# A change to a kernel

A Trainium2 kernel in Tile. Each change is traced through the code before it is run; then its result is given, and at the end why.

## The inputs

From the reference program:

~~~python
D_MODEL = 2048
BATCH = 1
SEQ = 256
DEPTH = 1
SB_HEADS = 8
SB_HEAD_DIM = 128
SB_WIDTH = SB_HEADS * SB_HEAD_DIM
Q_BLOCK = 128
S5_WIDTH = 1024
S5_GROUP = 16
S5_GROUPS = S5_WIDTH // S5_GROUP
S5_STATE = 64
ML_HEADS = 4
ML_HEAD_DIM = 256
ML_WIDTH = ML_HEADS * ML_HEAD_DIM
ML_CHUNK = 64
ML_CONV = 4
N_GROUPS = 4
EXPERTS_PER_GROUP = 8
N_EXPERTS = N_GROUPS * EXPERTS_PER_GROUP
TOP_K = 2
EXPERT_FF = 256
EPS = 1e-6
IN_SIZES = (SB_WIDTH, SB_WIDTH, SB_WIDTH,
            S5_WIDTH,
            ML_WIDTH, ML_WIDTH, ML_WIDTH, ML_WIDTH,
            ML_HEADS, ML_HEADS,
            D_MODEL, D_MODEL, D_MODEL)
IN_COLS = sum(IN_SIZES)
kernel_name = "hybrid_sb_s5_mlstm_hmoe_adaln"
~~~

The reference program's inputs, by name, type and shape:

~~~text
x: float32 [1, 256, 2048]
c: float32 [1, 2048]
norm_mix_g: float32 [1, 2048]
norm_moe_g: float32 [1, 2048]
final_g: float32 [2048]
w_ada: float32 [1, 2048, 12288]
b_ada: float32 [1, 12288]
w_in: float32 [1, 2048, 14344]
ml_conv: float32 [1, 4, 2048]
ml_i_bias: float32 [1, 4]
ml_f_bias: float32 [1, 4]
s5_lam_re: float32 [1, 64, 64]
s5_lam_im: float32 [1, 64, 64]
s5_log_dt: float32 [1, 64]
s5_b_re: float32 [1, 64, 64, 16]
s5_b_im: float32 [1, 64, 64, 16]
s5_c_re: float32 [1, 64, 16, 64]
s5_c_im: float32 [1, 64, 16, 64]
s5_d: float32 [1, 1024]
s5_w_glu: float32 [1, 1024, 1024]
p_sb: float32 [1, 1024, 2048]
p_s5: float32 [1, 1024, 2048]
p_ml: float32 [1, 1024, 2048]
w_out: float32 [1, 2048, 2048]
moe_w_group: float32 [1, 2048, 4]
moe_b_group: float32 [1, 4]
moe_w_router: float32 [1, 2048, 32]
moe_b_router: float32 [1, 32]
moe_w1: float32 [1, 32, 2048, 256]
moe_w3: float32 [1, 32, 2048, 256]
moe_w2: float32 [1, 32, 256, 2048]
~~~

## The kernel

This version passes the check below. Parts that the changes do not touch are left out, as marked.

~~~python
import math
from contextlib import ExitStack
import numpy as np
import concourse.bass as bass
import concourse.tile as tile
from concourse import mybir
from concourse._compat import with_exitstack
F32 = mybir.dt.float32
F32R = mybir.dt.float32r
I32 = mybir.dt.int32
AF = mybir.ActivationFunctionType
ALU = mybir.AluOpType
AX = mybir.AxisListType
PSUM = bass.MemoryType.PSUM
P = 128
D = 2048
T = 256
W = 1024
NE = 32
FF = 256
# ... lines 21 to 36 left out
def kernel_body(ctx: ExitStack, tc: tile.TileContext, A, out, dbg=None):
# ... lines 38 to 41 left out
    cp = pool("cp", bufs=1)
    st = pool("st", bufs=3)
    ps = pool("ps", bufs=4, space=PSUM)
    def psum(tag, name):
        return ps.tile([P, 512], F32, tag=tag, name=name)
    cst = cp.tile([P, CONST_COLS], F32, name="cst")
    nc.gpsimd.dma_start(out=cst, in_=A["consts"])
    ident = cst[:, 0:128]
# ... lines 50 to 52 left out
    ones = cst[:, 512:640]
    iota = cst[:, 640:768]
# ... lines 55 to 57 left out
    iota4 = cst[:, 1298:1302]
# ... lines 59 to 69 left out
    gmoe = cp.tile([P, 4, 4], F32, name="gmoe")
# ... lines 71 to 74 left out
    def load_raw(src_ap, shape, name, rp=None, bufs=None):
        raw = (rp or st).tile([P, 2048], F32, tag="raw", bufs=bufs, name=name)
        n = 1
        for s in shape:
            n *= s
        names = "abc"[:len(shape)]
        v = raw[:, :n]
        if len(shape) > 1:
            kw = {names[i]: shape[i] for i in range(len(shape))}
            v = v.rearrange(f"p ({' '.join(names)}) -> p {' '.join(names)}", **kw)
        nc.sync.dma_start(out=v, in_=src_ap)
        return v
    def split(src, shape, name):
        hi = st.tile([P, 1024], F32R, tag="hi", name=name + "h")
        lo = st.tile([P, 1024], F32R, tag="lo", name=name + "l")
        names = "abc"[:len(shape)]
        kw = {names[i]: shape[i] for i in range(len(shape))}
        hv, lv = hi, lo
        if len(shape) > 1:
            pat = f"p ({' '.join(names)}) -> p {' '.join(names)}"
            hv, lv = hi.rearrange(pat, **kw), lo.rearrange(pat, **kw)
        nc.scalar.copy(out=hv, in_=src)
        nc.vector.tensor_tensor(out=lv, in0=src, in1=hv.bitcast(F32), op=ALU.subtract)
        return hv, lv
    def wsplit(src_ap, name):
        raw = load_raw(src_ap, (4, 512), name)
        parts = [split(raw[:, 2 * h:2 * h + 2, :], (2, 512), f"{name}_{h}") for h in range(2)]
        return lambda kk: (parts[kk // 2][0][:, kk % 2], parts[kk // 2][1][:, kk % 2])
    def mm3(o, lhs, rhs, start, stop, **kw):
        nc.tensor.matmul(o, lhsT=lhs[0], rhs=rhs[0], start=start, stop=False, **kw)
        nc.tensor.matmul(o, lhsT=lhs[0], rhs=rhs[1], start=False, stop=False, **kw)
        nc.tensor.matmul(o, lhsT=lhs[1], rhs=rhs[0], start=False, stop=stop, **kw)
# ... lines 107 to 154 left out
    def transpose(o, i, n):
        nc.tensor.transpose(o, i, ident[:n, :n])
    def scoped(name, **kw):
        es = ExitStack()
        return es, es.enter_context(tc.tile_pool(name=name, bufs=1, reuse_waits="tile", **kw))
    dr = pool("dr", bufs=1, space=bass.MemoryType.DRAM)
# ... lines 161 to 163 left out
    modc = cp.tile([P, 6, 16], F32, name="modc")
    G1 = cp.tile([P, 16], F32, name="G1")
    def ada_cols(v, acc, ncols, kcols):
        pt = psum("ms", f"adac{v}_{kcols}")
# ... lines 168 to 187 left out
    def ada_rest():
        for v in (2, 3, 4, 5):
            for half in range(2):
                acc = pbp.tile([P, 1024], F32, tag="acc", bufs=1, name=f"accr{v}_{half}")
                for jr in range(4):
                    for kp in range(2):
                        c0 = v * D + 1024 * half
                        raw = load_raw(A["w_ada"][512 * jr:512 * jr + 512, c0:c0 + 1024]
# ... lines 196 to 211 left out
        for tt in range(2):
            junk = st.tile([P, D], F32, tag="raw", name=f"junk{tt}")
            nc.scalar.activation(junk, x_sb[:, tt, :], AF.Square, accum_out=ss[:, tt:tt + 1])
        nc.scalar.activation(rstd, ss, AF.Sqrt, bias=eps_t, scale=1.0 / D)
        nc.vector.reciprocal(rstd, rstd)
        for tt in range(2):
            nc.vector.tensor_scalar(x_sb[:, tt, :], x_sb[:, tt, :], rstd[:, tt:tt + 1], None, op0=ALU.mult)
    def hT_block(j):
        sl = slice(4 * j, 4 * j + 4)
# ... lines 221 to 223 left out
        for kp in range(2):
            pt = psum("ms", f"xT{j}_{kp}").rearrange("p (k t) -> p k t", k=2)
            for q in range(2):
                kk = 2 * kp + q
# ... lines 228 to 230 left out
            for q in range(2):
                kk = 2 * kp + q
                k = 4 * j + kk
                nc.scalar.activation(h[:, kk, :], pt[:, q, :], AF.Identity, bias=modc[:, 0, k:k + 1],
                                     scale=G1[:, k:k + 1])
        nc.scalar.copy(out=hT[0][:, sl, :], in_=h)
# ... lines 237 to 239 left out
    def s5_params():
# ... lines 241 to 254 left out
        V = nc.vector
        xr, xi = t32(), t32()
        V.tensor_tensor(out=v2(xr), in0=v2(lre), in1=dtb, op=ALU.mult)
        V.tensor_tensor(out=v2(xi), in0=v2(lim), in1=dtb, op=ALU.mult)
# ... lines 259 to 276 left out
        V.tensor_tensor(out=cm1, in0=sh, in1=sh, op=ALU.mult)
# ... lines 278 to 284 left out
        V.tensor_tensor(out=em, in0=em, in1=xc, op=ALU.mult)
        V.tensor_tensor(out=mk, in0=xc, in1=xr, op=ALU.is_equal)
        V.tensor_scalar(em2, er, 1.0, None, op0=ALU.subtract)
        V.tensor_tensor(out=em, in0=em, in1=em2, op=ALU.subtract)
        V.tensor_tensor(out=em, in0=em, in1=mk, op=ALU.mult)
        V.tensor_tensor(out=em, in0=em, in1=em2, op=ALU.add)
        nr, ni, lr = t32(), t32(), t32()
        V.tensor_tensor(out=nr, in0=em, in1=cm1, op=ALU.mult)
        V.tensor_tensor(out=nr, in0=nr, in1=em, op=ALU.add)
        V.tensor_tensor(out=nr, in0=nr, in1=cm1, op=ALU.add)
        V.tensor_tensor(out=ni, in0=er, in1=sn, op=ALU.mult)
        V.tensor_scalar(lr, cm1, 1.0, None, op0=ALU.add)
        V.tensor_tensor(out=lr, in0=lr, in1=er, op=ALU.mult)
        dn, t1, cr, ci = t32(), t32(), t32(), t32()
        V.tensor_tensor(out=dn, in0=lre, in1=lre, op=ALU.mult)
        V.tensor_tensor(out=t1, in0=lim, in1=lim, op=ALU.mult)
        V.tensor_tensor(out=dn, in0=dn, in1=t1, op=ALU.add)
        V.reciprocal(dn, dn)
        V.tensor_tensor(out=cr, in0=nr, in1=lre, op=ALU.mult)
        V.tensor_tensor(out=t1, in0=ni, in1=lim, op=ALU.mult)
        V.tensor_tensor(out=cr, in0=cr, in1=t1, op=ALU.add)
        V.tensor_tensor(out=cr, in0=cr, in1=dn, op=ALU.mult)
        V.tensor_tensor(out=ci, in0=ni, in1=lre, op=ALU.mult)
        V.tensor_tensor(out=t1, in0=nr, in1=lim, op=ALU.mult)
        V.tensor_tensor(out=ci, in0=ci, in1=t1, op=ALU.subtract)
        V.tensor_tensor(out=ci, in0=ci, in1=dn, op=ALU.mult)
        pt = psum("ms", "s5c")
# ... lines 312 to 319 left out
        V.tensor_copy(out=LI, in_=pt[:, 32:64])
        V.tensor_scalar(LIn, pt[:, 32:64], -1.0, None, op0=ALU.mult)
        V.tensor_copy(out=cf, in_=pt[:, 64:128].rearrange("p (r j) -> p r j", r=2))
# ... lines 323 to 334 left out
        for r, (a0, a1, op) in enumerate(((0, 1, ALU.subtract), (1, 0, ALU.add))):
            V.tensor_tensor(out=ta, in0=br, in1=cb(a0), op=ALU.mult)
            V.tensor_tensor(out=tb, in0=bi, in1=cb(a1), op=ALU.mult)
            for g in range(2):
                sl = slice(64 * g, 64 * g + 64)
# ... lines 340 to 352 left out
        for r, nm in enumerate(("s5_c_re", "s5_c_im")):
# ... lines 354 to 367 left out
        pt = psum("ms", "stgT")
        transpose(pt[:, :72], stg, 72)
        tapd = cp.tile([P, 72], F32, name="tapd")
        V.tensor_copy(out=tapd, in_=pt[:, :72])
        s5["tap"] = tapd[:, :64].rearrange("p (w c) -> p w c", w=4)
        s5["d"] = tapd[:, 64:72]
    def ev_copy(dst, c0, scale=None):
# ... lines 375 to 400 left out
    def s5_run():
# ... lines 402 to 405 left out
        V = nc.vector
        for tb in range(T // TB):
# ... lines 408 to 410 left out
            for r in range(2):
                for u4 in range(2):
                    bank = [psum("ms", f"bub{tb}_{r}_{u4}_{q}").rearrange("p (u t) -> p u t", u=4)
                            for q in range(4)]
                    for uu in range(4):
                        ut = 4 * u4 + uu
                        for q in range(4):
                            sl = slice(32 * q, 32 * q + 32)
# ... lines 419 to 423 left out
            for t in range(TB):
                cur = bu[:, :, :, t]
# ... lines 426 to 440 left out
            for u4 in range(2):
                pt = psum("ms", f"yc{tb}_{u4}").rearrange("p (u t) -> p u t", u=4)
                for uu in range(4):
                    ut = 4 * u4 + uu
                    for q in range(4):
                        sl = slice(32 * q, 32 * q + 32)
# ... lines 447 to 457 left out
        nc.scalar.copy(out=ygs[0], in_=yg)
        V.tensor_tensor(out=ygs[1], in0=yg, in1=ygs[0].bitcast(F32), op=ALU.subtract)
# ... lines 460 to 473 left out
    def gates_chunk():
# ... lines 475 to 479 left out
        wh = p1.tile([P, 16, 8], F32R, name="wifh")
        wl = p1.tile([P, 16, 8], F32R, name="wifl")
        nc.scalar.copy(out=wh, in_=wif)
        nc.vector.tensor_tensor(out=wl, in0=wif, in1=wh.bitcast(F32), op=ALU.subtract)
        bias8 = cp.tile([8, 1], F32, name="bias8")
        nc.gpsimd.dma_start(out=bias8[0:4], in_=A["ml_i_bias"].rearrange("(p o) -> p o", o=1))
        nc.gpsimd.dma_start(out=bias8[4:8], in_=A["ml_f_bias"].rearrange("(p o) -> p o", o=1))
        pt = psum("ms", "gif")
        for k in range(16):
            mm3(pt[:8, :T], (wh[:, k, :], wl[:, k, :]), (hT[0][:, k, :], hT[1][:, k, :]), k == 0, k == 15)
# ... lines 490 to 496 stand in the diff
        nc.scalar.activation(e4, f4, AF.Abs)
        nc.scalar.activation(e4, e4, AF.Exp, scale=-1.0)
        nc.scalar.activation(e4, e4, AF.Ln, bias=ones[:4, 0:1])
        V.scalar_tensor_tensor(f4, f4, 0.0, e4, op0=ALU.min, op1=ALU.subtract)
        on4 = cp.tile([4, T], F32, name="on4")
        nc.gpsimd.memset(on4, 1.0)
        V.tensor_tensor_scan(e4, on4, f4, 0.0, op0=ALU.mult, op1=ALU.add)
        F4 = e4
        a4 = i4
        V.tensor_tensor(out=a4, in0=i4, in1=F4, op=ALU.subtract)
        M4 = p1.tile([4, T], F32, name="M4")
        V.tensor_tensor_scan(M4, on4, a4, 0.0, op0=ALU.mult, op1=ALU.max)
        em4 = F4
        V.tensor_tensor(out=em4, in0=F4, in1=M4, op=ALU.add)
        nc.scalar.activation(em4, em4, AF.Exp, scale=-1.0)
# ... lines 512 to 515 left out
        V.tensor_copy(out=acol, in_=pa[:, :8].rearrange("p (s h) -> p s h", s=2))
# ... lines 517 to 524 left out
        V = nc.vector
# ... lines 526 to 532 left out
        nc.scalar.activation(E, E, AF.Exp, scale=-1.0)
# ... lines 534 to 544 left out
    def mlstm_out(h, hh, S, v_sb, o_sb, rec4, yd):
        V = nc.vector
        pn = psum("ms", f"num{h}").rearrange("p (v t) -> p v t", v=2)
        for vt in range(2):
            c0 = 256 * hh + 128 * vt
            for s in range(2):
                o, t0, t1 = SEG[s]
                nc.tensor.matmul(pn[:, vt, t0:t1], lhsT=v_sb[:, s, c0:c0 + 128], rhs=S[:, o:o + t1 - t0],
                                 start=(s == 0), stop=(s == 1))
        pr = psum("ms", f"rb{h}")
        nc.tensor.matmul(pr[:, :T], lhsT=sel4[:, h, :], rhs=rec4, start=True, stop=True)
        y = p1.tile([P, 2, T], F32, tag="mly", name=f"mly{h}")
# ... lines 557 to 563 stand in the diff
        nc.scalar.activation(r4, den_ps[:4, :T], AF.Abs)
        V.tensor_tensor(out=r4, in0=r4, in1=ml["em4"], op=ALU.max)
        V.reciprocal(r4, r4)
        return r4
    def sb_head(h, hh, qt, kt, v_sb, yd):
        V = nc.vector
        pz = psum("ms", f"z{h}")
        for s in range(2):
            o, t0, t1 = SEG[s]
            nc.tensor.matmul(pz[:, o:o + t1 - t0], lhsT=kt[:, hh, 128 * s:128 * s + 128], rhs=qt[:, hh, t0:t1],
# ... lines 574 to 577 left out
        nc.scalar.activation(l, l, AF.Exp, scale=-1.0)
        nc.scalar.activation(l, l, AF.Ln, bias=ones[:, 0:1])
        sp = p1.tile([P, 384], F32, tag="sbs", bufs=2, name=f"sbs{h}")
        V.scalar_tensor_tensor(sp, z, 0.0, l, op0=ALU.max, op1=ALU.add)
        V.scalar_tensor_tensor(l, z, 0.0, l, op0=ALU.min, op1=ALU.subtract)
        for o in (0, 256):
            V.tensor_tensor(out=sp[:, o:o + 128], in0=sp[:, o:o + 128], in1=lt, op=ALU.mult)
        pr = psum("ms", f"rest{h}")
        nc.tensor.matmul(pr[:, 0:256], lhsT=gt, rhs=sp[:, 0:256], start=True, stop=False)
        nc.tensor.matmul(pr[:, 128:256], lhsT=ones, rhs=sp[:, 256:384], start=False, stop=True)
        nc.tensor.matmul(pr[:, 256:384], lhsT=gt, rhs=sp[:, 256:384], start=True, stop=True)
        V.tensor_tensor(out=l, in0=l, in1=pr[:, :384], op=ALU.subtract)
        nc.scalar.activation(l, l, AF.Exp)
        for o in (0, 256):
            V.tensor_tensor(out=l[:, o:o + 128], in0=l[:, o:o + 128], in1=lt, op=ALU.mult)
        py = psum("ms", f"sy{h}")
        for s in range(2):
            o, t0, t1 = SEG[s]
            nc.tensor.matmul(py[:, t0:t1], lhsT=v_sb[:, s, 128 * hh:128 * hh + 128], rhs=l[:, o:o + t1 - t0],
# ... lines 597 to 603 stand in the diff
    mlq0 = {}
    def qk_tile(nm, i):
        mlq0[nm, i] = p1.tile([P, 4, T], F32, tag=f"{nm[-1]}{i}", name=f"{nm}{i}")
        return mlq0[nm, i]
    early = [ChanChunk(f"u{i}", rows4(w_in, COL["u"] + 512 * i), 16, hT, "mm", ev_copy(u_sb, 4 * i))
# ... lines 609 to 618 left out
    for _ in s5g:
# ... lines 620 to 648 left out
        for nm, t in (("mlq", mq), ("mlk", mk)):
# ... lines 650 to 655 left out
        for hh in range(2):
# ... lines 657 to 660 left out
        for hh in range(2):
            mlstm_out(2 * i + hh, hh, SS[hh], mv, mo, rec4, ymld)
    for i in range(2):
        sq, sk = qk_tile("sbq", i), qk_tile("sbk", i)
        for nm, t, sc in (("sbq", sq, 128.0 ** -0.5), ("sbk", sk, None)):
# ... lines 666 to 668 left out
        for hh in range(4):
# ... lines 670 to 679 left out
    def yload(nm, yd):
        y = ytiles(nm)
        raw = load_raw(yd, (8, T), nm + "r")
        nc.scalar.copy(out=y[0], in_=raw)
# ... lines 684 to 687 left out
        for c4 in range(4):
# ... lines 689 to 711 left out
    for _ in s5r:
# ... lines 713 to 716 left out
        for c4 in range(2):
# ... lines 718 to 720 left out
    for _ in adag:
# ... lines 722 to 724 left out
    mh = [cp.tile([P, 16, T], F32R, tag=f"H{i}", name=f"mh{i}") for i in range(2)]
    for c4 in range(4):
        sl = slice(4 * c4, 4 * c4 + 4)
        nc.scalar.copy(out=mh[0][:, sl, :], in_=mT[:, sl, :])
        nc.vector.tensor_tensor(out=mh[1][:, sl, :], in0=mT[:, sl, :], in1=mh[0][:, sl, :].bitcast(F32),
                                op=ALU.subtract)
# ... lines 731 to 762 stand in the diff
        nc.scalar.activation(r, r, AF.Sqrt, bias=eps_t, scale=1.0 / D)
# ... lines 764 to 812 stand in the diff
        mx = sm([P, 2], nm + "mx")
        V.tensor_reduce(out=mx, in_=src, axis=AX.X, op=ALU.max)
        oh = sm([P, 2, n], nm + "oh")
        mn = sm([P, 2], nm + "mn")
        V.tensor_tensor(out=oh, in0=src, in1=mx[:, :, None].to_broadcast([P, 2, n]), op=ALU.is_equal)
        V.scalar_tensor_tensor(oh, oh, -100.0, iot[:, None, :].to_broadcast([P, 2, n]), op0=ALU.mult, op1=ALU.add)
        V.tensor_reduce(out=mn, in_=oh, axis=AX.X, op=ALU.min)
        V.tensor_tensor(out=oh, in0=oh, in1=mn[:, :, None].to_broadcast([P, 2, n]), op=ALU.is_equal)
        return mx, oh
    gm, oh = first_max(G, 4, iota4, "g")
    prk = psum("ms", "rank")
# ... lines 824 to 849 stand in the diff
    gw = sm([P, 2], "gw")
    V.tensor_reduce(out=gw, in_=ex, axis=AX.X, op=ALU.add)
    V.reciprocal(gw, gw)
    eg4 = sm([P, 2, 8, 4], "eg4")
    V.tensor_tensor(out=eg4, in0=E.rearrange("p t g e -> p t e g"),
                    in1=oh[:, :, None, :].to_broadcast([P, 2, 8, 4]), op=ALU.mult)
    eg = sm([P, 2, 8], "eg")
    V.tensor_reduce(out=eg, in_=eg4, axis=AX.X, op=ALU.add)
# ... lines 858 to 862 left out
    V.tensor_tensor(out=dd, in0=v2, in1=v1, op=ALU.subtract)
    nc.scalar.activation(dd, dd, AF.Exp)
    w1t = sm([P, 2], "w1t")
    V.tensor_scalar(w1t, dd, 1.0, None, op0=ALU.add)
    V.reciprocal(w1t, w1t)
    V.tensor_tensor(out=w1t, in0=w1t, in1=gw, op=ALU.mult)
    V.tensor_tensor(out=dd, in0=dd, in1=w1t, op=ALU.mult)
    V.tensor_tensor(out=oh1, in0=oh1, in1=w1t[:, :, None].to_broadcast([P, 2, 8]), op=ALU.mult)
# ... lines 871 to 917 stand in the diff
        parts = [split(raw[:, :, 2 * h:2 * h + 2, :].rearrange("p w k f -> p k w f"), (2, 2, 256),
                       f"w13_{e}_{j}_{h}") for h in range(2)]
# ... lines 920 to 934 stand in the diff
        pt = psum("ms", f"hT{e}")
        for f in range(2):
            transpose(pt[:, 128 * f:128 * f + 128], s1[:, 128 * f:128 * f + 128], P)
        hh = [pd.tile([P, 2, 128], F32R, tag=f"hh{i}", bufs=2, name=f"hh{i}_{e}") for i in range(2)]
# ... lines 939 to 1053 stand in the diff
    s5_log_dt=(64,), s5_b_re=(64, 64, 16), s5_b_im=(64, 64, 16), s5_c_re=(64, 16, 64), s5_c_im=(64, 16, 64),
    s5_d=(W,), s5_w_glu=(W, W), p_sb=(W, D), p_s5=(W, D), p_ml=(W, D), w_out=(D, D), moe_w_group=(D, 4),
    moe_b_group=(4,), moe_w_router=(D, 32), moe_b_router=(32,), moe_w1=(NE, D, FF), moe_w3=(NE, D, FF),
    moe_w2=(NE, FF, D))
def kernel(**inputs):
    import concourse.bacc as bacc
# ... lines 1060 to 1072 left out
~~~

## The check

Each version is built for the chip and then run in the instruction-level simulator with its race detector on. The run must end, and the outputs must be finite and agree with the reference within bounds. A version can fail by a data race, a semaphore race, a deadlock, NaN or inf, wrong values, a read of memory that it has not written, or a refusal by the build. The simulator fills memory that was never written with NaN and refuses most reads of bytes that still belong to an earlier tile. Tile gives a tile its slot at its first write; tiles of one tag take their slots in the order in which the code first writes them, while other ready work may be reordered; a deadlock over slots is found when the kernel is built.

## Change 1, to the kernel above

~~~diff
--- before.py
+++ after.py
@@ -490,7 +490,7 @@
         g8 = p1.tile([8, T], F32, name="g8")
         nc.scalar.activation(g8, pt[:8, :T], AF.Identity, bias=bias8)
         f4 = p1.tile([4, T], F32, tag="f4", name="f4")
-        nc.sync.dma_start(out=f4, in_=g8[4:8, :])
+        nc.gpsimd.dma_start(out=f4, in_=g8[4:8, :])
         i4 = g8[0:4, :]
         V = nc.vector
         e4 = p1.tile([4, T], F32, name="e4")
@@ -557,7 +557,7 @@
         for vt in range(2):
             V.tensor_tensor(out=y[:, vt, :], in0=o_sb[:, 2 * hh + vt, :], in1=pr[:, :T], op=ALU.mult)
         V.tensor_tensor(out=y, in0=y, in1=pn, op=ALU.mult)
-        nc.sync.dma_start(out=yd[:, 2 * h:2 * h + 2, :], in_=y)
+        nc.gpsimd.dma_start(out=yd[:, 2 * h:2 * h + 2, :], in_=y)
     def mlstm_rec(den_ps):
         V = nc.vector
         r4 = p1.tile([4, T], F32, tag="f4", name="r4")
@@ -597,7 +597,7 @@
                              start=(s == 0), stop=(s == 1))
         y = p1.tile([P, T], F32, tag="sby", bufs=2, name=f"sby{h}")
         nc.scalar.copy(out=y, in_=py[:, :T])
-        nc.sync.dma_start(out=yd[:, h, :], in_=y)
+        nc.gpsimd.dma_start(out=yd[:, h, :], in_=y)
     w_in = A["w_in"]
     u_sb = pbp.tile([P, 8, T], F32, tag="u", name="u_sb")
     s5g = s5_params()
@@ -731,32 +731,68 @@
     p2s.close()
     pu.close()
     pb.close()
+    V = nc.vector
     pd = pool("pd", bufs=1, reuse_waits="tile")
     x1 = pd.tile([P, 2, D], F32, name="x1")
     nc.sync.dma_start(out=x1, in_=A["x"].rearrange("(t p) d -> p t d", p=P))
-    def bcast_rows(v, dst):
-        for j in range(4):
-            dg = pd.tile([P, 128, 4], F32, tag="dg", name=f"dg{v}{j}")
-            nc.vector.tensor_tensor(out=dg, in0=ident[:, :, None].to_broadcast([P, 128, 4]),
-                                    in1=modc[:, v, None, 4 * j:4 * j + 4].to_broadcast([P, 128, 4]), op=ALU.mult)
-            pt = psum("ms", f"bc{v}{j}")
-            nc.tensor.matmul(pt, lhsT=ones, rhs=dg.rearrange("p q k -> p (q k)"), start=True, stop=True)
-            nc.scalar.copy(out=dst[:, 512 * j:512 * j + 512], in_=pt)
-    gb = pd.tile([P, D], F32, tag="gb", name="g1b")
-    bcast_rows(2, gb)
+    grow = dr.tile([2, D], F32, name="grow")
+    def gate_row(i, v):
+        nc.gpsimd.dma_start(out=grow[i].rearrange("(j q k) -> q j k", q=P, k=4),
+                            in_=modc[:, v, :].rearrange("p (j k) -> p j k", k=4))
+        dst = pd.tile([P, D], F32, tag="gb", name=f"gb{v}")
+        nc.gpsimd.dma_start(out=dst, in_=grow[i].rearrange("(o c) -> o c", o=1).to_broadcast([P, D]))
+        return dst
+    gb1 = gate_row(0, 2)
+    wr = pd.tile([P, 16, 36], F32, name="wr")
+    for nm, n, o in (("moe_w_group", 4, 0), ("moe_w_router", 32, 4)):
+        wt = pd.tile([P, 4, 4 * n], F32, tag="jk", bufs=2, name=f"{nm}_t")
+        nc.gpsimd.dma_start(out=wt, in_=A[nm].rearrange("(j p k) c -> p j (k c)", p=P, k=4))
+        nc.gpsimd.tensor_copy(out=wr[:, :, o:o + n], in_=wt.rearrange("p j (k c) -> p (j k) c", k=4))
+    rb = pd.tile([1, 36], F32, name="rb")
+    nc.gpsimd.dma_start(out=rb[:, 0:4], in_=A["moe_b_group"].rearrange("(o c) -> o c", o=1))
+    nc.gpsimd.dma_start(out=rb[:, 4:36], in_=A["moe_b_router"].rearrange("(o c) -> o c", o=1))
+    G2 = cp.tile([P, 16], F32, name="G2")
+    V.scalar_tensor_tensor(G2, modc[:, 4, :], 1.0, gmoe.rearrange("p j k -> p (j k)"), op0=ALU.add, op1=ALU.mult)
+    wg = pd.tile([P, 16, 36], F32, name="wg")
+    V.tensor_tensor(out=wg, in0=wr, in1=G2[:, :, None].to_broadcast([P, 16, 36]), op=ALU.mult)
     ssp = cp.tile([P, 2, 4], F32, name="ssp")
-    jk = pd.tile([P, 512], F32, tag="jk", bufs=2, name="jk0")
+    L2 = pd.tile([P, 36], F32, name="L2")
+    def shift_logits():
+        pt = psum("ms", "l2r")
+        for k in range(16):
+            nc.tensor.matmul(pt[:1, :36], lhsT=modc[:, 3, k:k + 1], rhs=wr[:, k, :], start=(k == 0), stop=(k == 15))
+        row = pd.tile([1, 36], F32, name="l2row")
+        V.tensor_tensor(out=row, in0=pt[:1, :36], in1=rb, op=ALU.add)
+        pt = psum("ms", "l2b")
+        nc.tensor.matmul(pt[:, :36], lhsT=ones[0:1, :], rhs=row, start=True, stop=True)
+        V.tensor_copy(out=L2, in_=pt[:, :36])
+    L1 = pd.tile([P, 2, 36], F32, name="L1")
     def ev_out(c4):
         def f(tt, b):
             sl = slice(512 * c4, 512 * c4 + 512)
             tmp = pd.tile([P, 512], F32, tag="jk", bufs=2, name=f"ot{c4}{tt}")
-            nc.vector.tensor_tensor(out=tmp, in0=b, in1=gb[:, sl], op=ALU.mult)
-            nc.vector.tensor_tensor(out=x1[:, tt, sl], in0=x1[:, tt, sl], in1=tmp, op=ALU.add)
-            nc.scalar.activation(tmp, x1[:, tt, sl], AF.Square, accum_out=ssp[:, tt, c4:c4 + 1])
+            V.tensor_tensor(out=tmp, in0=b, in1=gb1[:, sl], op=ALU.mult)
+            V.tensor_tensor(out=x1[:, tt, sl], in0=x1[:, tt, sl], in1=tmp, op=ALU.add)
+            sq = pd.tile([P, 512], F32, tag="sq", name=f"sq1_{c4}{tt}")
+            nc.scalar.activation(sq, x1[:, tt, sl], AF.Square, accum_out=ssp[:, tt, c4:c4 + 1])
+            pt = psum("ms", f"x1T{c4}{tt}").rearrange("p (k t) -> p k t", k=4)
+            for kk in range(4):
+                transpose(pt[:, kk, :], x1[:, tt, 512 * c4 + kk:512 * c4 + 512:4], P)
+            xt = pd.tile([P, 4, 128], F32, tag="x1T", bufs=2, name=f"x1Ts{c4}{tt}")
+            V.tensor_copy(out=xt, in_=pt)
+            pt = psum("ms", f"logits{c4}{tt}")
+            for kk in range(4):
+                nc.tensor.matmul(pt[:, :36], lhsT=xt[:, kk, :], rhs=wg[:, 4 * c4 + kk, :], start=(kk == 0),
+                                 stop=(kk == 3))
+            if c4 == 0:
+                V.tensor_copy(out=L1[:, tt, :], in_=pt[:, :36])
+            else:
+                V.tensor_tensor(out=L1[:, tt, :], in0=L1[:, tt, :], in1=pt[:, :36], op=ALU.add)
+            if c4 == 0 and tt == 1:
+                shift_logits()
         return f
     for c4 in range(4):
         TokChunk(f"wo{c4}", rows_kp(A["w_out"], 512 * c4), 16, mh, "mm", ev_out(c4)).run()
-    V = nc.vector
     def rstd_of(ssparts, nm):
         r = cp.tile([P, 2], F32, name=nm)
         V.tensor_reduce(out=r, in_=ssparts, axis=AX.X, op=ALU.add)
@@ -764,49 +800,13 @@
         V.reciprocal(r, r)
         return r
     r2 = rstd_of(ssp, "r2")
-    G2 = cp.tile([P, 16], F32, name="G2")
-    V.scalar_tensor_tensor(G2, modc[:, 4, :], 1.0, gmoe.rearrange("p j k -> p (j k)"), op0=ALU.add, op1=ALU.mult)
-    xnt = [pd.tile([P, D], F32, tag="XG1", bufs=3, name=f"xn2_{i}") for i in range(2)]
-    xs = [cp.tile([P, 2, D], F32R, tag=f"H{i}", name=f"xs{i}") for i in range(2)]
-    for tt in range(2):
-        V.tensor_scalar(xnt[tt], x1[:, tt, :], r2[:, tt:tt + 1], None, op0=ALU.mult)
-    h2t = [pd.tile([P, 8, T], F32, tag="XG0", bufs=3, name=f"h2T{i}") for i in range(2)]
-    for j in range(4):
-        for kp in range(2):
-            pt = psum("ms", f"h2p{j}{kp}").rearrange("p (k t) -> p k t", k=2)
-            for q in range(2):
-                kk = 2 * kp + q
-                for tt in range(2):
-                    transpose(pt[:, q, tt * 128:tt * 128 + 128], xnt[tt][:, 512 * j + kk:512 * j + 512:4], P)
-            for q in range(2):
-                k = 4 * j + 2 * kp + q
-                if q == 0:
-                    nc.scalar.activation(h2t[k // 8][:, k % 8, :], pt[:, q, :], AF.Identity, bias=modc[:, 3, k:k + 1],
-                                         scale=G2[:, k:k + 1])
-                else:
-                    V.tensor_scalar(h2t[k // 8][:, k % 8, :], pt[:, q, :], G2[:, k:k + 1], modc[:, 3, k:k + 1], op0=ALU.mult,
-                                    op1=ALU.add)
-    wr = pd.tile([P, 16, 36], F32, name="wr")
-    for nm, n, o in (("moe_w_group", 4, 0), ("moe_w_router", 32, 4)):
-        wt = pd.tile([P, 4, 4 * n], F32, tag="jk", bufs=2, name=f"{nm}_t")
-        nc.gpsimd.dma_start(out=wt, in_=A[nm].rearrange("(j p k) c -> p j (k c)", p=P, k=4))
-        nc.gpsimd.tensor_copy(out=wr[:, :, o:o + n], in_=wt.rearrange("p j (k c) -> p (j k) c", k=4))
-    rb = pd.tile([P, 36], F32, name="rb")
-    nc.gpsimd.dma_start(out=rb[:, 0:4], in_=A["moe_b_group"].rearrange("(o c) -> o c", o=1).to_broadcast([P, 4]))
-    nc.gpsimd.dma_start(out=rb[:, 4:36], in_=A["moe_b_router"].rearrange("(o c) -> o c", o=1).to_broadcast([P, 32]))
-    pl = psum("ms", "logits")
-    for tt in range(2):
-        for k in range(16):
-            nc.tensor.matmul(pl[:, 36 * tt:36 * tt + 36], lhsT=h2t[k // 8][:, k % 8, 128 * tt:128 * tt + 128], rhs=wr[:, k, :],
-                             start=(k == 0), stop=(k == 15))
-    for tt in range(2):
-        nc.scalar.copy(out=xs[0][:, tt, :], in_=xnt[tt])
-        V.tensor_tensor(out=xs[1][:, tt, :], in0=xnt[tt], in1=xs[0][:, tt, :].bitcast(F32), op=ALU.subtract)
+    gb2 = gate_row(1, 5)
     def sm(shape, nm):
         return pd.tile(shape, F32, name=nm)
     lg = sm([P, 2, 36], "lg")
-    V.tensor_tensor(out=lg, in0=pl[:, :72].rearrange("p (t c) -> p t c", t=2),
-                    in1=rb[:, None, :].to_broadcast([P, 2, 36]), op=ALU.add)
+    for tt in range(2):
+        V.scalar_tensor_tensor(lg[:, tt, :], L1[:, tt, :], r2[:, tt:tt + 1], L2, op0=ALU.mult,
+                               op1=ALU.add)
     G = lg[:, :, 0:4]
     E = lg[:, :, 4:36].rearrange("p t (g e) -> p t g e", g=4)
     def first_max(src, n, iot, nm):
@@ -824,26 +824,50 @@
     nc.tensor.matmul(prk[:, 0:4], lhsT=lt, rhs=oh[:, 0, :], start=True, stop=True)
     nc.tensor.matmul(prk[:, 4:8], lhsT=ones, rhs=oh[:, 0, :], start=True, stop=False)
     nc.tensor.matmul(prk[:, 4:8], lhsT=lt, rhs=oh[:, 1, :], start=False, stop=True)
+    xs = [cp.tile([P, 2, D], F32R, tag=f"H{i}", name=f"xs{i}") for i in range(2)]
+    def xs_piece(tt, c):
+        sl = slice(1024 * c, 1024 * c + 1024)
+        nc.scalar.activation(xs[0][:, tt, sl], x1[:, tt, sl], AF.Copy, scale=r2[:, tt:tt + 1])
+        V.scalar_tensor_tensor(xs[1][:, tt, sl], x1[:, tt, sl], r2[:, tt:tt + 1], xs[0][:, tt, sl].bitcast(F32),
+                               op0=ALU.mult, op1=ALU.subtract)
+    xs_piece(0, 0)
     rk4 = sm([P, 2, 4], "rk4")
     V.tensor_tensor(out=rk4, in0=prk[:, :8].rearrange("p (t g) -> p t g", t=2), in1=oh, op=ALU.mult)
     rank = sm([P, 2], "rank_t")
     V.tensor_reduce(out=rank, in_=rk4, axis=AX.X, op=ALU.add)
     sel = pd.tile([P, 2, 4, 128], F32R, name="sel")
-    for tt in range(2):
-        for g in range(4):
+    def sel_group(g):
+        for tt in range(2):
             V.tensor_scalar(sel[:, tt, g, :], iota, rank[:, tt:tt + 1], oh[:, tt, g:g + 1], op0=ALU.is_equal,
                             op1=ALU.mult)
-    cnt_ps = psum("ms", "cnt")
-    for tt in range(2):
-        nc.tensor.matmul(cnt_ps[:1, 0:4], lhsT=ones[:, 0:1], rhs=oh[:, tt, :], start=(tt == 0), stop=(tt == 1))
-    big = pd.tile([1, 4], F32, name="big")
-    cnt2 = pd.tile([1, 2], F32, name="cnt2")
-    V.tensor_reduce(out=cnt2[:, 0:1], in_=cnt_ps[:1, 0:4], axis=AX.X, op=ALU.max)
-    V.tensor_scalar(big, cnt_ps[:1, 0:4], 128.5, 8.0, op0=ALU.is_ge, op1=ALU.mult)
-    V.tensor_tensor(out=big, in0=big, in1=iota4[:1], op=ALU.mult)
-    V.tensor_reduce(out=cnt2[:, 1:2], in_=big, axis=AX.X, op=ALU.max)
-    cnti = pd.tile([1, 2], I32, name="cnti")
-    V.tensor_copy(out=cnti, in_=cnt2)
+    sel_group(0)
+    xs_piece(1, 0)
+    xs_piece(0, 1)
+    xs_piece(1, 1)
+    def gather(g):
+        XG = [pd.tile([P, 16, P], F32R, tag=f"XG{i}", bufs=2, name=f"XG{i}_{g}") for i in range(2)]
+        for j in range(4):
+            pt = psum("ms", f"xg{g}{j}").rearrange("p (k s) -> p k s", k=4)
+            for kk in range(4):
+                for i in range(2):
+                    for tt in range(2):
+                        nc.tensor.matmul(pt[:, kk, :], lhsT=xs[i][:, tt, 512 * j + kk:512 * j + 512:4],
+                                         rhs=sel[:, tt, g, :], start=(i == 0 and tt == 0),
+                                         stop=(i == 1 and tt == 1))
+            h = pd.tile([P, 4, P], F32, tag="x1T", bufs=2, name=f"hg{g}{j}")
+            for kk in range(4):
+                k = 4 * j + kk
+                if kk % 2 == 0:
+                    nc.scalar.activation(h[:, kk, :], pt[:, kk, :], AF.Identity, bias=modc[:, 3, k:k + 1],
+                                         scale=G2[:, k:k + 1])
+                else:
+                    V.tensor_scalar(h[:, kk, :], pt[:, kk, :], G2[:, k:k + 1], modc[:, 3, k:k + 1], op0=ALU.mult,
+                                    op1=ALU.add)
+            xh, xl = (XG[i][:, 4 * j:4 * j + 4, :] for i in range(2))
+            nc.scalar.copy(out=xh, in_=h)
+            V.tensor_tensor(out=xl, in0=h, in1=xh.bitcast(F32), op=ALU.subtract)
+        return XG
+    XG = gather(0)
     ex = sm([P, 2, 4], "ex")
     V.tensor_tensor(out=ex, in0=G, in1=gm[:, :, None].to_broadcast([P, 2, 4]), op=ALU.subtract)
     nc.scalar.activation(ex, ex, AF.Exp)
@@ -871,47 +895,41 @@
     V.tensor_tensor(out=oh2, in0=oh2, in1=dd[:, :, None].to_broadcast([P, 2, 8]), op=ALU.mult)
     within = sm([P, 2, 8], "within")
     V.tensor_tensor(out=within, in0=oh1, in1=oh2, op=ALU.add)
-    selT = pd.tile([P, 4, T], F32R, name="selT")
     gg = pd.tile([P, 4, 8], F32, name="gg")
-    pg = psum("ms", "gg")
-    for g in range(4):
+    def slot_gates(g):
+        pg = psum("ms", f"gg{g}")
         for tt in range(2):
-            nc.tensor.matmul(pg[:, 8 * g:8 * g + 8], lhsT=sel[:, tt, g, :].bitcast(F32), rhs=within[:, tt, :],
+            nc.tensor.matmul(pg[:, :8], lhsT=sel[:, tt, g, :].bitcast(F32), rhs=within[:, tt, :],
                              start=(tt == 0), stop=(tt == 1))
-    V.tensor_copy(out=gg, in_=pg[:, :32].rearrange("p (g e) -> p g e", g=4))
-    for g2 in range(2):
-        pt = psum("ms", f"selT{g2}").rearrange("p (g t) -> p g t", g=2)
-        for gi in range(2):
-            for tt in range(2):
-                transpose(pt[:, gi, 128 * tt:128 * tt + 128], sel[:, tt, 2 * g2 + gi, :].bitcast(F32), P)
-        nc.scalar.copy(out=selT[:, 2 * g2:2 * g2 + 2, :], in_=pt)
-    def gather(pr):
-        XG = [[None, None], [None, None]]
-        for j in range(4):
-            if j % 2 == 0:
-                for i in range(2):
-                    XG[i][j // 2] = pd.tile([P, 8, T], F32R, tag=f"XG{i}", bufs=3, name=f"XG{i}_{pr}_{j}")
-            for kp in range(2):
-                pt = psum("ms", f"xg{pr}{j}{kp}").rearrange("p (k s) -> p k s", k=2)
-                for q in range(2):
-                    kk = 2 * kp + q
-                    for i in range(2):
-                        for tt in range(2):
-                            nc.tensor.matmul(pt[:, q, :], lhsT=xs[i][:, tt, 512 * j + kk:512 * j + 512:4],
-                                             rhs=sel[:, tt, 2 * pr:2 * pr + 2, :].rearrange("p g s -> p (g s)"),
-                                             start=(i == 0 and tt == 0), stop=(i == 1 and tt == 1))
-                h = pd.tile([P, 2, T], F32, tag="hg", bufs=2, name=f"hg{pr}{j}{kp}")
-                k0 = 4 * j + 2 * kp
-                for q in range(2):
-                    k = k0 + q
-                    nc.scalar.activation(h[:, q, :], pt[:, q, :], AF.Identity, bias=modc[:, 3, k:k + 1],
-                                         scale=G2[:, k:k + 1])
-                xh, xl = (XG[i][k0 // 8][:, k0 % 8:k0 % 8 + 2, :] for i in range(2))
-                nc.scalar.copy(out=xh, in_=h)
-                V.tensor_tensor(out=xl, in0=h, in1=xh.bitcast(F32), op=ALU.subtract)
-        return XG
+        V.tensor_copy(out=gg[:, g, :], in_=pg[:, :8])
+    def sel_T(g):
+        pt = psum("ms", f"selT{g}")
+        for tt in range(2):
+            transpose(pt[:, 128 * tt:128 * tt + 128], sel[:, tt, g, :].bitcast(F32), P)
+        o = pd.tile([P, T], F32R, tag="selT", bufs=2, name=f"selTs{g}")
+        nc.scalar.copy(out=o, in_=pt[:, :T])
+        return o
+    slot_gates(0)
+    for g in range(1, 4):
+        sel_group(g)
+    cnt_ps = psum("ms", "cnt")
+    for tt in range(2):
+        nc.tensor.matmul(cnt_ps[:1, 0:4], lhsT=ones[:, 0:1], rhs=oh[:, tt, :], start=(tt == 0), stop=(tt == 1))
+    big = pd.tile([1, 4], F32, name="big")
+    cnt2 = pd.tile([1, 2], F32, name="cnt2")
+    V.tensor_reduce(out=cnt2[:, 0:1], in_=cnt_ps[:1, 0:4], axis=AX.X, op=ALU.max)
+    V.tensor_scalar(big, cnt_ps[:1, 0:4], 128.5, 8.0, op0=ALU.is_ge, op1=ALU.mult)
+    V.tensor_tensor(out=big, in0=big, in1=iota4[:1], op=ALU.mult)
+    V.tensor_reduce(out=cnt2[:, 1:2], in_=big, axis=AX.X, op=ALU.max)
+    cnti = pd.tile([1, 2], I32, name="cnti")
+    V.tensor_copy(out=cnti, in_=cnt2)
+    nraw = [0]
+    def moe_raw(name):
+        nraw[0] += 1
+        rp = st if nraw[0] % 5 in (0, 2, 4) else pd
+        return rp.tile([P, 2048], F32, tag="raw", bufs=3 if rp is st else 2, name=name)
     def moe_w13(e, j):
-        raw = st.tile([P, 2048], F32, tag="raw", name=f"w13_{e}_{j}").rearrange("p (w k f) -> p w k f", w=2, k=4)
+        raw = moe_raw(f"w13_{e}_{j}").rearrange("p (w k f) -> p w k f", w=2, k=4)
         for wi, nm in enumerate(("moe_w1", "moe_w3")):
             nc.sync.dma_start(out=raw[:, wi], in_=A[nm][e, 512 * j:512 * j + 512, :]
                               .rearrange("(p k) f -> p k f", k=4))
@@ -920,15 +938,14 @@
         def get(kk):
             return tuple(parts[kk // 2][i][:, kk % 2].rearrange("p w f -> p (w f)") for i in range(2))
         return get
-    def expert(e, XG, gi, py):
+    def expert_in(e, XG):
         g, el = divmod(e, 8)
         ph = psum("ms", f"h{e}")
         for j in range(4):
             w = moe_w13(e, j)
             for kk in range(4):
                 k = 4 * j + kk
-                sl = slice(128 * gi, 128 * gi + 128)
-                mm3(ph, (XG[0][k // 8][:, k % 8, sl], XG[1][k // 8][:, k % 8, sl]), w(kk), k == 0, k == 15)
+                mm3(ph, (XG[0][:, k, :], XG[1][:, k, :]), w(kk), k == 0, k == 15)
         s1 = pd.tile([P, FF], F32, tag="s1", bufs=2, name=f"s1_{e}")
         nc.scalar.activation(s1, ph[:, :FF], AF.Silu)
         V.scalar_tensor_tensor(s1, ph[:, FF:], gg[:, g, el:el + 1], s1, op0=ALU.mult, op1=ALU.mult)
@@ -939,115 +956,153 @@
         pv = pt[:, :256].rearrange("p (f s) -> p f s", f=2)
         nc.scalar.copy(out=hh[0], in_=pv)
         V.tensor_tensor(out=hh[1], in0=pv, in1=hh[0].bitcast(F32), op=ALU.subtract)
+        return hh
+    def expert_out(e, hh, py):
+        el = e % 8
+        w = []
         for f in range(2):
-            raw = load_raw(A["moe_w2"][e, 128 * f:128 * f + 128, :], (2048,), f"w2_{e}_{f}")
+            raw = moe_raw(f"w2_{e}_{f}")
+            nc.sync.dma_start(out=raw, in_=A["moe_w2"][e, 128 * f:128 * f + 128, :])
+            w.append(raw)
+        for f in range(2):
             for half in range(2):
-                wh, wl = split(raw[:, 1024 * half:1024 * half + 1024], (1024,), f"w2s_{e}_{f}_{half}")
+                wh, wl = split(w[f][:, 1024 * half:1024 * half + 1024], (1024,), f"w2s_{e}_{f}_{half}")
                 for c in range(2):
                     sl = slice(512 * c, 512 * c + 512)
                     mm3(py[2 * half + c], (hh[0][:, f], hh[1][:, f]), (wh[:, sl], wl[:, sl]),
                         el == 0 and f == 0, el == 7 and f == 1)
-    gb2 = pd.tile([P, D], F32, tag="gb", name="g2b")
-    bcast_rows(5, gb2)
-    ss2 = cp.tile([P, 2, 4], F32, name="ss2")
-    def combine(lhs, rhs, nm):
+    def last_out(e, hh, py):
+        w = []
+        for half in range(2):
+            raw = moe_raw(f"w2_{e}_{half}").rearrange("p (f c) -> p f c", f=2)
+            nc.sync.dma_start(out=raw, in_=A["moe_w2"][e, :, 1024 * half:1024 * half + 1024]
+                              .rearrange("(f p) c -> p f c", p=P))
+            w.append(raw)
+        for c in range(4):
+            sl = slice(512 * (c % 2), 512 * (c % 2) + 512)
+            wh, wl = split(w[c // 2][:, :, sl], (2, 512), f"w2s_{e}_{c}")
+            for f in range(2):
+                mm3(py[c], (hh[0][:, f], hh[1][:, f]), (wh[:, f], wl[:, f]), False, f == 1)
+    def evac(yh, g, py, c):
+        sl = slice(512 * c, 512 * c + 512)
+        t = pd.tile([P, 512], F32, tag="jk", bufs=2, name=f"yt{g}_{c}")
+        V.tensor_tensor(out=t, in0=py[c], in1=gb2[:, sl], op=ALU.mult)
+        nc.scalar.copy(out=yh[0][:, sl], in_=t)
+        V.tensor_tensor(out=yh[1][:, sl], in0=t, in1=yh[0][:, sl].bitcast(F32), op=ALU.subtract)
+    def combine(lhs, rhs, nm, c, after=None):
+        sl = slice(512 * c, 512 * c + 512)
         for tt in range(2):
+            pt = psum("ms", f"sc{nm}{tt}{c}")
+            for i, r in enumerate(rhs):
+                nc.tensor.matmul(pt, lhsT=lhs[:, 128 * tt:128 * tt + 128], rhs=r[:, sl],
+                                 start=(i == 0), stop=(i == len(rhs) - 1))
+            V.tensor_tensor(out=x1[:, tt, sl], in0=x1[:, tt, sl], in1=pt, op=ALU.add)
+            if after is not None:
+                after(c, tt, sl)
+    def overflow():
+        load = dict(min_val=0, skip_runtime_bounds_check_because="counted in the kernel")
+        _, (nmax,) = nc.values_load_multi_w_load_instructions(cnti[0:1, 0:1], max_val=T, **load)
+        with tc.If(nmax > 128):
+            _, (e0,) = nc.values_load_multi_w_load_instructions(cnti[0:1, 1:2], engines=[mybir.EngineType.SP],
+                                                                max_val=24, **load)
+            rk2 = pd.tile([P, 2], F32, name="rk2")
+            V.tensor_scalar(rk2, rank, 128.0, None, op0=ALU.subtract)
+            so = pd.tile([P, 2, 128], F32R, tag="x1T", bufs=2, name="so")
+            for tt in range(2):
+                V.tensor_scalar(so[:, tt, :], iota, rk2[:, tt:tt + 1], None, op0=ALU.is_equal)
+            soT = pd.tile([P, T], F32, tag="x1T", bufs=2, name="soT")
+            pt = psum("ms", "soTp")
+            for tt in range(2):
+                transpose(pt[:, 128 * tt:128 * tt + 128], so[:, tt, :].bitcast(F32), P)
+            nc.scalar.copy(out=soT, in_=pt[:, :T])
+            go = pd.tile([P, 8], F32, name="go")
+            pt = psum("ms", "gop")
+            for tt in range(2):
+                nc.tensor.matmul(pt[:, :8], lhsT=so[:, tt, :].bitcast(F32), rhs=within[:, tt, :], start=(tt == 0),
+                                 stop=(tt == 1))
+            V.tensor_copy(out=go, in_=pt[:, :8])
+            xo = pd.tile([P, 16, P], F32, tag="XG0", bufs=2, name="xo")
+            for k in range(16):
+                c0 = 512 * (k // 4) + k % 4
+                pt = psum("ms", f"xo{k}")
+                for i in range(2):
+                    for tt in range(2):
+                        nc.tensor.matmul(pt[:, :128], lhsT=xs[i][:, tt, c0:c0 + 509:4], rhs=so[:, tt, :],
+                                         start=(i == 0 and tt == 0), stop=(i == 1 and tt == 1))
+                nc.scalar.activation(xo[:, k, :], pt[:, :128], AF.Identity, bias=modc[:, 3, k:k + 1],
+                                     scale=G2[:, k:k + 1])
+            py2 = [psum("mm", f"yo{c}") for c in range(4)]
+            for el in range(8):
+                ph = psum("ms", f"ho{el}")
+                for j in range(4):
+                    raw = st.tile([P, 2048], F32, tag="raw", name=f"o13_{el}_{j}")
+                    rv = raw.rearrange("p (w k f) -> p w k f", w=2, k=4)
+                    for wi, nm in enumerate(("moe_w1", "moe_w3")):
+                        nc.sync.dma_start(out=rv[:, wi], in_=A[nm][bass.ds(e0 + el, 1), 512 * j:512 * j + 512, :]
+                                          .rearrange("o (p k) f -> p (o k) f", k=4))
+                    for kk in range(4):
+                        k = 4 * j + kk
+                        nc.tensor.matmul(ph, lhsT=xo[:, k, :], rhs=rv[:, :, kk, :], start=(k == 0), stop=(k == 15))
+                s1 = pd.tile([P, FF], F32, tag="s1", bufs=2, name=f"so1_{el}")
+                nc.scalar.activation(s1, ph[:, :FF], AF.Silu)
+                V.scalar_tensor_tensor(s1, ph[:, FF:], go[:, el:el + 1], s1, op0=ALU.mult, op1=ALU.mult)
+                pt = psum("ms", f"hoT{el}")
+                for f in range(2):
+                    transpose(pt[:, 128 * f:128 * f + 128], s1[:, 128 * f:128 * f + 128], P)
+                ho = pd.tile([P, 2, P], F32, tag="hh0", bufs=2, name=f"ho_{el}")
+                nc.scalar.copy(out=ho, in_=pt[:, :T].rearrange("p (f s) -> p f s", f=2))
+                for f in range(2):
+                    raw = st.tile([P, 2048], F32, tag="raw", name=f"o2_{el}_{f}")
+                    nc.sync.dma_start(out=raw, in_=A["moe_w2"][bass.ds(e0 + el, 1), 128 * f:128 * f + 128, :]
+                                      .rearrange("o p n -> p (o n)"))
+                    for c in range(4):
+                        nc.tensor.matmul(py2[c], lhsT=ho[:, f, :], rhs=raw[:, 512 * c:512 * c + 512],
+                                         start=(el == 0 and f == 0), stop=(el == 7 and f == 1))
+            yo = pd.tile([P, D], F32, tag="XG0", bufs=2, name="yo")
             for c in range(4):
-                sl = slice(512 * c, 512 * c + 512)
-                pt = psum("ms", f"sc{nm}{tt}{c}")
-                for i, r in enumerate(rhs):
-                    nc.tensor.matmul(pt, lhsT=lhs[:, 128 * tt:128 * tt + 128], rhs=r[:, sl],
-                                     start=(i == 0), stop=(i == len(rhs) - 1))
-                tmp = pd.tile([P, 512], F32, tag="jk", bufs=2, name=f"sct{nm}{tt}{c}")
-                V.tensor_tensor(out=tmp, in0=pt, in1=gb2[:, sl], op=ALU.mult)
-                V.tensor_tensor(out=x1[:, tt, sl], in0=x1[:, tt, sl], in1=tmp, op=ALU.add)
-    XG = None
+                V.tensor_tensor(out=yo[:, 512 * c:512 * c + 512], in0=py2[c], in1=gb2[:, 512 * c:512 * c + 512],
+                                op=ALU.mult)
+            for c in range(4):
+                combine(soT, [yo], "o", c)
+    pend = None
     for g in range(4):
-        if g % 2 == 0:
-            XG = gather(g // 2)
         py = [psum("mm", f"y{g}_{c}") for c in range(4)]
+        cur, XGn = XG, None
         for el in range(8):
-            expert(8 * g + el, XG, g % 2, py)
-        yh = [pd.tile([P, D], F32R, tag=f"Y{i}", name=f"yh{i}_{g}") for i in range(2)]
-        for c in range(4):
-            sl = slice(512 * c, 512 * c + 512)
-            nc.scalar.copy(out=yh[0][:, sl], in_=py[c])
-            V.tensor_tensor(out=yh[1][:, sl], in0=py[c], in1=yh[0][:, sl].bitcast(F32), op=ALU.subtract)
+            e = 8 * g + el
+            hh = expert_in(e, cur)
+            (last_out if e == NE - 1 else expert_out)(e, hh, py)
+            if el == 0 and pend is not None:
+                sT = sel_T(g - 1)
+                for c in range(4):
+                    combine(sT, pend, str(g - 1), c)
+            if el == 4 and g < 3:
+                slot_gates(g + 1)
+                XG = gather(g + 1)
         if g < 3:
-            combine(selT[:, g, :], yh, str(g))
-    load = dict(min_val=0, skip_runtime_bounds_check_because="counted in the kernel")
-    _, (nmax,) = nc.values_load_multi_w_load_instructions(cnti[0:1, 0:1], max_val=T, **load)
-    with tc.If(nmax > 128):
-        _, (e0,) = nc.values_load_multi_w_load_instructions(cnti[0:1, 1:2], engines=[mybir.EngineType.SP],
-                                                            max_val=24, **load)
-        rk2 = pd.tile([P, 2], F32, name="rk2")
-        V.tensor_scalar(rk2, rank, 128.0, None, op0=ALU.subtract)
-        so = pd.tile([P, 2, 128], F32R, tag="hg", bufs=2, name="so")
-        for tt in range(2):
-            V.tensor_scalar(so[:, tt, :], iota, rk2[:, tt:tt + 1], None, op0=ALU.is_equal)
-        soT = pd.tile([P, T], F32, tag="hg", bufs=2, name="soT")
-        pt = psum("ms", "soTp")
-        for tt in range(2):
-            transpose(pt[:, 128 * tt:128 * tt + 128], so[:, tt, :].bitcast(F32), P)
-        nc.scalar.copy(out=soT, in_=pt[:, :T])
-        go = pd.tile([P, 8], F32, name="go")
-        pt = psum("ms", "gop")
-        for tt in range(2):
-            nc.tensor.matmul(pt[:, :8], lhsT=so[:, tt, :].bitcast(F32), rhs=within[:, tt, :], start=(tt == 0),
-                             stop=(tt == 1))
-        V.tensor_copy(out=go, in_=pt[:, :8])
-        xo = pd.tile([P, 16, P], F32, tag="XG0", bufs=3, name="xo")
-        for k in range(16):
-            c0 = 512 * (k // 4) + k % 4
-            pt = psum("ms", f"xo{k}")
-            for i in range(2):
-                for tt in range(2):
-                    nc.tensor.matmul(pt[:, :128], lhsT=xs[i][:, tt, c0:c0 + 509:4], rhs=so[:, tt, :],
-                                     start=(i == 0 and tt == 0), stop=(i == 1 and tt == 1))
-            nc.scalar.activation(xo[:, k, :], pt[:, :128], AF.Identity, bias=modc[:, 3, k:k + 1],
-                                 scale=G2[:, k:k + 1])
-        py2 = [psum("mm", f"yo{c}") for c in range(4)]
-        for el in range(8):
-            ph = psum("ms", f"ho{el}")
-            for j in range(4):
-                raw = st.tile([P, 2048], F32, tag="raw", name=f"o13_{el}_{j}")
-                rv = raw.rearrange("p (w k f) -> p w k f", w=2, k=4)
-                for wi, nm in enumerate(("moe_w1", "moe_w3")):
-                    nc.sync.dma_start(out=rv[:, wi], in_=A[nm][bass.ds(e0 + el, 1), 512 * j:512 * j + 512, :]
-                                      .rearrange("o (p k) f -> p (o k) f", k=4))
-                for kk in range(4):
-                    k = 4 * j + kk
-                    nc.tensor.matmul(ph, lhsT=xo[:, k, :], rhs=rv[:, :, kk, :], start=(k == 0), stop=(k == 15))
-            s1 = pd.tile([P, FF], F32, tag="s1", bufs=2, name=f"so1_{el}")
-            nc.scalar.activation(s1, ph[:, :FF], AF.Silu)
-            V.scalar_tensor_tensor(s1, ph[:, FF:], go[:, el:el + 1], s1, op0=ALU.mult, op1=ALU.mult)
-            pt = psum("ms", f"hoT{el}")
-            for f in range(2):
-                transpose(pt[:, 128 * f:128 * f + 128], s1[:, 128 * f:128 * f + 128], P)
-            ho = pd.tile([P, 2, P], F32, tag="ho", name=f"ho_{el}")
-            nc.scalar.copy(out=ho, in_=pt[:, :T].rearrange("p (f s) -> p f s", f=2))
-            for f in range(2):
-                raw = st.tile([P, 2048], F32, tag="raw", name=f"o2_{el}_{f}")
-                nc.sync.dma_start(out=raw, in_=A["moe_w2"][bass.ds(e0 + el, 1), 128 * f:128 * f + 128, :]
-                                  .rearrange("o p n -> p (o n)"))
-                for c in range(4):
-                    nc.tensor.matmul(py2[c], lhsT=ho[:, f, :], rhs=raw[:, 512 * c:512 * c + 512],
-                                     start=(el == 0 and f == 0), stop=(el == 7 and f == 1))
-        yo = pd.tile([P, D], F32, tag="XG0", bufs=3, name="yo")
-        for c in range(4):
-            nc.scalar.copy(out=yo[:, 512 * c:512 * c + 512], in_=py2[c])
-        combine(soT, [yo], "o")
-    combine(selT[:, 3, :], yh, "3")
+            pend = [pd.tile([P, D], F32R, tag=f"Y{i}", name=f"yh{i}_{g}") for i in range(2)]
+            for c in range(4):
+                evac(pend, g, py, c)
+    sT = sel_T(3)
+    fg = pd.tile([P, D], F32, tag="XG0", bufs=2, name="fg")
+    nc.gpsimd.dma_start(out=fg, in_=A["final_g"].rearrange("(o c) -> o c", o=1).to_broadcast([P, D]))
+    ss3 = cp.tile([P, 2, 4], F32, name="ss3")
+    def square(c, tt, sl):
+        sq = pd.tile([P, 512], F32, tag="sq", name=f"sq{tt}{c}")
+        nc.scalar.activation(sq, x1[:, tt, sl], AF.Square, accum_out=ss3[:, tt, c:c + 1])
+    pend = [pd.tile([P, D], F32R, tag=f"Y{i}", name=f"yh{i}_3") for i in range(2)]
+    for c in range(4):
+        evac(pend, 3, py, c)
+    overflow()
+    for c in range(4):
+        combine(sT, pend, "3", c, square)
+    r3 = rstd_of(ss3, "r3")
     for tt in range(2):
-        for c in range(4):
-            sl = slice(512 * c, 512 * c + 512)
-            tmp = pd.tile([P, 512], F32, tag="jk", bufs=2, name=f"sq{tt}{c}")
-            nc.scalar.activation(tmp, x1[:, tt, sl], AF.Square, accum_out=ss2[:, tt, c:c + 1])
-    fg = load_raw(A["final_g"].rearrange("(o c) -> o c", o=1).to_broadcast([P, D]), (D,), "fg")
-    r3 = rstd_of(ss2, "r3")
-    for tt in range(2):
-        V.scalar_tensor_tensor(x1[:, tt, :], x1[:, tt, :], r3[:, tt:tt + 1], fg, op0=ALU.mult, op1=ALU.mult)
-        nc.sync.dma_start(out=out[128 * tt:128 * tt + 128, :], in_=x1[:, tt, :])
+        for h in range(2):
+            sl = slice(1024 * h, 1024 * h + 1024)
+            V.scalar_tensor_tensor(x1[:, tt, sl], x1[:, tt, sl], r3[:, tt:tt + 1], fg[:, sl], op0=ALU.mult,
+                                   op1=ALU.mult)
+            nc.sync.dma_start(out=out[128 * tt:128 * tt + 128, sl], in_=x1[:, tt, sl])
 _SHAPES = dict(
     x=(T, D), c=(D,), norm_mix_g=(D,), norm_moe_g=(D,), final_g=(D,), w_ada=(D, 6 * D), b_ada=(6 * D,),
     w_in=(D, 14344), ml_conv=(4, 2 * W), ml_i_bias=(4,), ml_f_bias=(4,), s5_lam_re=(64, 64), s5_lam_im=(64, 64),
~~~

### Trace

1. Hunks in order.
- `f4`, `mly` and `sby` stores: queue changes from sync to gpsimd.
- New `grow` DRAM tile [2, D], with `gate_row` filling tag `gb`. `wr`, `rb` [1, 36] and `G2` move up. New: `wg`, `L1`, `L2`, `sq`, `x1T`.
- `ev_out` transposes x1 and forms logits in bank tag `ms`.
- `xnt`, `h2t` and the old logits go; `lg` = L1·r2 + L2.
- `xs` comes from `xs_piece`; `sel` is written per group; `gather(g)` has tags `XG0/XG1`, bufs=2, [P,16,128].
- `slot_gates`, `sel_T` (tag `selT`, 2) and `moe_raw` over st (3) and pd (2). `expert` is split in two, with `last_out` for expert 31.
- `evac` multiplies by `gb2`; `combine` is per column block; overflow becomes a function; `fg` takes tag `XG0`; output goes in halves.

2. Queue moves. `f4` is read by the later Abs, and `yd` by `load_raw` on sync. Can a gpsimd DMA be outrun by the sync read? Tile tracks the tiles `f4` and `yd` and waits on DMA completion. The operands are plain F32 SBUF/DRAM, which SWDGE carries. Ordered.

3. `gate_row`. Write: `grow[i].rearrange("(j q k) -> q j k", q=P, k=4)` from `modc[:, v, :]` as [128,4,4]. Column 512j+4q+k receives modc[q, v, 4j+k]. The removed diagonal form gave dg[q, q, k] at column 512j+4q+k, the same value. The second DMA reads what the first wrote in DRAM. The Trainium skill's page "DMA: Bandwidth & Descriptors" says one queue does not order these, so a completion wait is required; `grow` is a pool tile in `dr`, so its RAW edge exists. Row 1 touches other bytes than row 0. `modc[:, 5]` is finished by `for _ in adag` earlier.

4. Tag `gb` has one slot. `gb2 = gate_row(1, 5)` stands after all four `TokChunk(...).run()` calls, whose `ev_out` reads gb1. The last gb1 read precedes gb2 in the code, so no cycle.

5. Router algebra. Old: logits = Σ(x1·r2·G2 + shift)·w + b. New: L1 = Σ x1·(G2·w), L2 = Σ shift·w + b, lg = r2·L1 + L2. Channels: the transpose slice `512 * c4 + kk:512 * c4 + 512:4` gives channel 512c4+kk+4p on partition p. `wr` rows "(j p k)" put channel 512j+4p+k at index 4j+k, and `wg[:, 4 * c4 + kk]` matches. For c4=0, kk=0: channels 0,4,...,508; last, c4=3, kk=3: 1539,...,2047. `G2` and `modc[:,3,k]` use the same layout. All fp32, so only rounding differs.

6. L1 first write: c4==0 copies, c4>0 adds, for each tt. `L2` is written once, at c4=0, tt=1. Does anything read it earlier? Only `lg`. `rb` gets columns 0:4 and 4:36. `row` is [1,36]; K=1 with `ones[0:1, :]` broadcasts to 128 partitions. Legal shapes; one PSUM input per Vector operation.

7. PSUM groups. `x1T` has four transposes of 128 columns, 512 fp32, one bank. `logits` is one group over kk. In `gather`, kk=0 runs four matmuls and closes before kk=1 starts. A later start clears bits, not data, by the PSUM page of the Trainium skill, and closed groups do not accumulate again. `ms` 4 plus `mm` 4 is eight banks.

8. `xs_piece`. Activation Copy with `scale=r2[:, tt:tt + 1]`: the ScalarE page allows a per-partition scale pointer; no pointer bias is given. Residual = x1·r2 − xs0. The four pieces (0,0),(1,0),(0,1),(1,1) cover 2×2048. They stand before `gather(0)`. Tag `H{i}` is free once the wo chunks have read mh.

9. `sel` and gates. gather(0) needs only group 0, written by `sel_group(0)`. Groups 1..3 follow `slot_gates(0)`. gather(1), slot_gates(1) come at g=0, el=4, after `for g in range(1, 4)`. `gg[:, g, el]` is read by experts of g only after slot_gates(g). `within` precedes slot_gates(0).

10. XG slots. XG_0 in A, XG_1 in B (g=0, el=4). XG_2 at g=1, el=4 takes A, whose last reader was expert 7. XG_3 takes B. `cur` holds the old list while `XG` is rebound. `fg` takes A after expert 23. `xo` takes B after expert 31. Does `yo` ask for fg's slot, while fg is read after overflow? Slots come from a free pool, and xo's last reader is `ph` of el=7, before yo's write. B is free, so yo goes there. Closed by the free pool.

11. `moe_raw`. Counts 1..5 go pd, st, pd, st, st; then repeat. Six per expert. `expert_out` holds two at once: counts 5,6 are st, pd; 11,12 are pd, st. Two in st, as at counts 4,5, still fit bufs=3. Each is released in code order, so the sync queue does not wait on a later tile.

12. `last_out`. raw [P, 2, 1024], view "(f p) c -> p f c"; half = c//2, slice 512·(c%2), into py[c]. c=3 gives columns 1536..2047. start False, since e=24 started the group; stop at f=1. Other experts: start at el=0, f=0.

13. `Y` slots, bufs=1. pend of g=0 is combined at g=1, el=0, before the g=1 pend is made. The same holds for g=3: pend of 2 is read at g=3, el=0, and evac 3 comes later. evac reads py before the next py or py2 reuses `mm`. In evac, gb2 scales columns before the token scatter; the scatter acts on rows, so the product is equal. Overflow's yo also has gb2.

14. Overflow tags: `so`, `soT` take both x1T slots, free since gather(3); `ho` takes hh0. sT, pend and fg live across the If in other slots. Squares are taken after the last add to each x1 block; ss3 is filled for 2×4, then r3.

15. Space in pd, KiB. Removed: dg 2, XG 16, hg 4, selT 2, ho 1 (25). Added: wg 2.25, sq 2, x1T 4, raw 16, under 1 of small tiles. Total does not grow past the old one.

16. Weighing: no fault found. The riskiest access is `yo` beside the live `fg` in two-slot `XG0`, closed by xo's last read in the el=7 matmuls before yo's first write. Next is the DRAM round trip through `grow`, ordered by tile tracking. TokChunk's interior is left out. The forecast is a pass.

Verdict before the run: it passes the check (chance of passing: 82 in 100).

### Result

The version deadlocked.

~~~text
DeadlockException: Deadlock detected!
Tile xo_17261 (needed by I-17242, BassTileConditionalBlock from kernel.py::1005) is waiting for a slot of tag 'XG0' of pool 'pd' (bufs=2); only 1 of that tag's slots is held (by fg_17214), but this control-flow block can't start until as many are free as its body uses.
If the tiles on a line above must be live at the same time, raise bufs= for their tag or give some of them another tag.
  line 1124, in kernel: with tile.TileContext(nc) as tc:
~~~

## Trying a fix

The message says the conditional block (kernel.py::1005) cannot start: its body's `xo` waits for tag `XG0` of pool `pd`, bufs=2, of which `fg` holds one. `overflow()` asks `XG0` for both `xo` and `yo`, and the block needs that count free before it starts. The change gives `fg` tag `XG0` and loads it before `overflow()`, while its only reader, the final `scalar_tensor_tensor`, stands after it. So `fg` waits behind the block and the block behind `fg`. That `xo` dies before `yo` is written does not help; step 10 counted slots inside the body. The repair here leaves two `XG0` slots free and keeps `fg` across the block. `XG1` fits: same 8 KiB slots, two of them, none used in the body. This keeps the early load, which moving the lines below `overflow()` would give up.

~~~diff
--- before.py
+++ after.py
@@ -1085,5 +1085,5 @@
                 evac(pend, g, py, c)
     sT = sel_T(3)
-    fg = pd.tile([P, D], F32, tag="XG0", bufs=2, name="fg")
+    fg = pd.tile([P, D], F32, tag="XG1", bufs=2, name="fg")
     nc.gpsimd.dma_start(out=fg, in_=A["final_g"].rearrange("(o c) -> o c", o=1).to_broadcast([P, D]))
     ss3 = cp.tile([P, 2, 4], F32, name="ss3")
~~~

`fg` takes the `XG1` slot last read by expert 23, while gather(3) holds the other; nothing asks for `XG1` later. `XG0` is then wholly free after expert 31. Of the body's other tags, `x1T`, `s1`, `hh0`, `raw`, `ms` and `mm` have no tile held across the block; `sT` and `pend` lie in `selT` and `Y`. Space is unchanged. The remaining risk is a race or build refusal in the rewritten tail that the deadlock hid. Chance of passing: 85 in 100.

The patched version passed the check.

The run confirms that, with `fg` in `XG1`, the block finds its `XG0` slots and the whole check passes; the patched version was not run on a chip. The patch cures the fault and gives up nothing: the load still stands before `overflow()`. By the same count, giving `yo` tag `XG1` instead would leave one tile wanted and one held in `XG0`.

## Why change 1 failed

The rule that decides the case comes from the message: a control-flow block starts only when as many slots of a tag are free, or already held by tiles its body uses, as its body uses, counted up to the tag's `bufs`. Two tiles are counted for `XG0`, although `yo` is first written after the last read of `xo`. Before the change, `XG0` had `bufs=3`, and `fg` was loaded by `load_raw` into `raw` after the block, so no tile held across the block shared the tag.

On a chip. The build stops while the instructions are being ordered, so no program exists and nothing reaches a chip.

The trace in hindsight. Step 10 went wrong. It asked about `yo` and the live `fg`, the right pair, and closed with "B is free, so yo goes there. Closed by the free pool." That assumed that it is enough for slots to be handed out one by one inside the `If`. The block is scheduled as one unit, and its demand is taken at the start.

Step 14 repeats the error: "sT, pend and fg live across the If in other slots". For `fg` that fails, since it shares the two slots of `XG0` with `xo` and `yo`; it holds only in the patched version. Step 16 named the same access as the riskiest and closed it by the same order of reads.

The printed code showed three things: `tag="XG0", bufs=2` on all three tiles, `fg` written before `overflow()` and read after it, and the diff lowering `bufs=3` to 2 while moving `fg` out of `raw`. The count is two wanted plus one held against two slots.

To carry over. When a change lowers `bufs` of a tag, moves a tile's first write ahead of a `tc.If` or gives the tag another tile there or in the body, add the tiles of that tag held across the block and not used in its body to those its body uses, the latter counted up to the tag's `bufs` (the body writes eight `ho` tiles in the two slots of `hh0`, and the patched version builds). The sum must not exceed `bufs`. Below that limit, do not let one body tile reuse another's slot to make the sum fit.
